# A change to a kernel

A Trainium2 kernel in Tile. Each change is traced through the code before it is run; then its result is given, and at the end why.

## The inputs

From the reference program:

~~~python
D_MODEL = 1024
BATCH = 1
SEQ = 256
DEPTH = 2
GRID_W = 64
CTX_LEN = 256
EPS = 1e-6
NEG_INF = -1e30
N_MOD = 6
D_FF = 4 * D_MODEL
ROPE_BASE = 10000.0
HY_WIDTH = D_MODEL // 2
HY_SHORT = 3
HY_EMB = 33
HY_BANDS = (HY_EMB - 1) // 2
HY_HIDDEN = 64
HY_TARGET = 1e-2
HY_FAST_PCT = 0.3
HY_SLOW_PCT = 1.5
HY_MIN_DECAY = -math.log(HY_TARGET) / HY_SLOW_PCT
HY_MAX_DECAY = -math.log(HY_TARGET) / HY_FAST_PCT
ATT_HEADS = 8
ATT_KV_HEADS = 2
ATT_GROUP = ATT_HEADS // ATT_KV_HEADS
HEAD_DIM = 64
ATT_WIDTH = ATT_HEADS * HEAD_DIM
KV_WIDTH = ATT_KV_HEADS * HEAD_DIM
WINDOW = 128
BLOCK = 128
EV_IN = 3 * HY_WIDTH + ATT_WIDTH + 2 * KV_WIDTH
EV_OUT = HY_WIDTH + ATT_WIDTH
RET_HEADS = 4
RET_DK = D_MODEL // RET_HEADS
RET_DV = 2 * RET_DK
RET_CHUNK = 128
RET_QK = RET_HEADS * RET_DK
RET_V = RET_HEADS * RET_DV
OD_IN = 2 * RET_QK + 3 * RET_V
OD_OUT = RET_V
N_EVEN = (DEPTH + 1) // 2
N_ODD = DEPTH // 2
kernel_name = 'hybrid_hyena_swa_retention_dit'
~~~

The reference program's inputs, by name, type and shape:

~~~text
x: float32 [1, 256, 1024]
c: float32 [1, 1024]
ctx: float32 [1, 256, 1024]
c_ctx: float32 [1024]
ada_w: float32 [2, 1024, 6144]
ada_b: float32 [2, 6144]
norm_mix_g: float32 [2, 1024]
norm_mlp_g: float32 [2, 1024]
mlp_w1: float32 [2, 1024, 4096]
mlp_w2: float32 [2, 4096, 1024]
ev_w_in: float32 [1, 1024, 2304]
ev_w_out: float32 [1, 1024, 1024]
hy_conv_w: float32 [1, 3, 1536]
hy_conv_b: float32 [1, 1536]
hy_w1: float32 [1, 33, 64]
hy_b1: float32 [1, 64]
hy_w2: float32 [1, 64, 64]
hy_b2: float32 [1, 64]
hy_w3: float32 [1, 64, 1024]
hy_freq: float32 [1, 64]
hy_decay: float32 [1, 2, 512]
hy_bias: float32 [1, 512]
attn_sink: float32 [1, 8]
od_w_in: float32 [1, 1024, 8192]
od_w_out: float32 [1, 2048, 1024]
ret_log_rate: float32 [1, 2, 4]
final_g: float32 [1024]
~~~

## The kernel

This version passes the check below. Parts that the changes do not touch are left out, as marked.

~~~python
import math
import numpy as np
import concourse.bass as bass
import concourse.tile as tile
from concourse import mybir
F32 = mybir.dt.float32
F32R = mybir.dt.float32r
BF16 = mybir.dt.bfloat16
AF = mybir.ActivationFunctionType
ALU = mybir.AluOpType
AX = mybir.AxisListType
P = 128
D = 1024
KT = 8
SEQ = 256
TOK = 512
D_FF = 4096
EPS = 1e-6
GRID_W = 64
HY = 512
NFREQ = 256
NEG = -1e30
TWO_PI = 2.0 * math.pi
MAGIC = 1.5 * 2.0**23
RET_HEADS = 4
PRIO = 400
NORM_PRIO = 700
START_PRIO = 2000
T2_MLP, T2_EVEN, T2_ODD = 8, 8, 6
EVEN_MORE = 1
SPREAD2 = 2
SH_A, SC_A, G_A, SH_M, SC_M, G_M = range(6)
PAR = {}
_n = 0
for _name, _w in (
    ("cc", 16), ("mix_g0", 8), ("mix_g1", 8), ("mlp_g0", 8), ("mlp_g1", 8), ("fin_g", 8),
    ("ada_b0", 48), ("ada_b1", 48), ("conv_w", 36), ("conv_b", 12),
    ("sink", 8), ("rate", 8), ("hy", 3),
):
    PAR[_name] = (_n, _n + _w)
    _n += _w
N_PAR = _n
CST = {}
_n = 0
for _name, _w in (("ident", 128), ("tneg", 2), ("wf", 2)):
    CST[_name] = (_n, _n + _w)
    _n += _w
N_CST = _n
def unit_list():
    u = []
    def a(name, kts, c0):
        u.append((name, tuple(kts), tuple(range(c0, c0 + 128))))
    def b(name, cols, js=range(4)):
        for j in js:
            u.append((name, (2 * j, 2 * j + 1), tuple(cols)))
    def mlp(layer):
        def w1(g):
            if g == 0:
                b(f"w1_{layer}", range(512))
            for m in range(4 if g == 0 else 0, 8):
                a(f"w1_{layer}", range(8), g * 1024 + m * 128)
        def w2(g):
            for m in range(8):
                a(f"w2_{layer}", range(8 * g, 8 * g + 8), m * 128)
# ... lines 65 to 70 left out
    def qcols(t):
        return [*range(iq + 64 * t, iq + 64 * t + 64), *range(iq + 64 * (4 + t), iq + 64 * (4 + t) + 64)]
    b("ev_in", [*range(ik, ik + 128), *range(iv, iv + 128), *qcols(0), *qcols(1)])
    for t in (2, 3):
        u.append(("ev_in", tuple(range(8)), tuple(qcols(t))))
    for i in range(4):
        a("ev_in", range(8), 512 + 128 * i)
# ... lines 78 to 94 left out
def od_out_units(u, hd):
    for mp in range(4):
        u.append(("od_out", tuple(range(4 * hd, 4 * hd + 4)), tuple(range(256 * mp, 256 * mp + 256))))
class Build:
    def __init__(self, tc, I, out, dbg=None):
        self.tc, self.nc, self.I, self.out, self.dbg = tc, tc.nc, I, out, dbg
        nc = self.nc
        self.V, self.S, self.G, self.PE = nc.vector, nc.scalar, nc.gpsimd, nc.tensor
        self.queue = []
        self.engines = {mybir.EngineType.PE, mybir.EngineType.Activation, mybir.EngineType.DVE}
        self.n_units = len(unit_list())
        self.unit_made = 0
    def dump(self, name, ap):
        if self.dbg is not None and name in self.dbg:
            self.nc.sync.dma_start(self.dbg[name], ap)
    def mm(self, o, lhsT, rhs, start, stop):
        return self.PE.matmul(o, lhsT=lhsT, rhs=rhs, start=start, stop=stop)
    def mm3(self, o, lhs, rhs, first, last):
        (lh, ll), (rh, rl) = lhs, rhs
        self.mm(o, lh, rh, first, False)
        self.mm(o, lh, rl, False, False)
        self.last_mm = self.mm(o, ll, rh, False, last).ins
    def tt(self, o, a, b, op, eng=None):
        (eng or self.V).tensor_tensor(o, a, b, op=op)
    def lo(self, o, x, hi, eng=None):
        self.tt(o, x, hi.bitcast(F32), ALU.subtract, eng)
    def psm(self):
        return self.ps.tile([P, 512], F32, tag="m", name="psm", bufs=3)
    def psa(self):
        return self.ps.tile([P, 512], F32, tag="a", name="psa", bufs=3)
    def four(self):
        return [self.psm(), self.psm(), self.psm(), self.psa()]
    def psd(self):
        return self.ps.tile([P, 512], F32, tag="d", name="psd", bufs=1)
    def psn(self):
        return self.ps.tile([P, 512], F32, tag="n", name="psn", bufs=1)
    def t2(self, n=512):
        return self.tmp2.tile([P, n], F32, tag="t2", name="t2", bufs=self.n_t2)
    def nq(self):
        return self.tmp.tile([P, 512], F32, tag="nq", name="nq", bufs=4)
    def raw(self, src):
        t = self.wp.tile([P, 1024], F32, tag="raw", name="raw", bufs=5)
        self.last_dma = self.nc.sync.dma_start(t, src).ins
        return t
    def unit_raw(self):
        src = self.raw(self.I["w"][self.unit_made])
        self.unit_made += 1
        return src
    def make_unit(self, src=None):
        with self.tc.high_priority(PRIO):
            src = src or self.unit_raw()
            hi = self.wp.tile([P, 1024], F32R, tag="wh", name="wh", bufs=3)
            lo = self.wp.tile([P, 1024], F32R, tag="wl", name="wl", bufs=3)
            self.S.copy(hi, src)
            self.lo(lo, src, hi)
        return hi, lo
    def make_ahead(self):
        if self.unit_made < self.n_units:
            self.queue.append(self.make_unit())
    def unit(self, ahead=2):
        while len(self.queue) < ahead and self.unit_made < self.n_units:
            self.queue.append(self.make_unit())
        return self.queue.pop(0)
    def ada_mm(self, ps, kt, j, n, rhs):
        self.PE.matmul(
            ps[32 * j : 32 * j + 32, 0:n], lhsT=self.csil[:, kt, :], rhs=rhs,
            start=kt == 0, stop=kt == 7, tile_position=(0, 32 * j),
        )
    def ada_out(self, layer, ps, n, runs):
        sb = self.tmp.tile([P, n], F32, tag="ad", name="ad", bufs=1)
        self.S.copy(sb, ps[:, 0:n])
        yield 1
        nb = n // P
        ps2 = ps
        for b in range(nb):
            self.PE.transpose(ps2[:, P * b : P * b + P], sb[:, P * b : P * b + P], self.ident)
        src = ps2[:, 0:n].rearrange("p (b j x) -> p j b x", b=nb, j=4)
        for vec, kt, nk, f in runs:
            nj = nk // nb
            m = self.mod[layer][:, vec, kt : kt + nk]
            p0 = PAR[f"ada_b{layer}"][0] + 8 * vec + kt
            bias = self.par[:, p0 : p0 + nk].rearrange("p (j b) -> p j b", b=nb).unsqueeze(3).to_broadcast([P, nj, nb, 2])
            self.tt(m.rearrange("p (j b) i -> p j b i", b=nb), src[:, f // nb : f // nb + nj, :, 0:2], bias, ALU.add)
            if vec in (SC_A, SC_M):
                g0 = PAR[("mix_g" if vec == SC_A else "mlp_g") + str(layer)][0] + kt
                g = self.par[:, g0 : g0 + nk].unsqueeze(2).to_broadcast([P, nk, 2])
                self.V.scalar_tensor_tensor(m, m, 1.0, g, op0=ALU.add, op1=ALU.mult)
    def ada_first(self, fg):
        raws = []
        for c in range(4):
            if c == 2:
                self.first_raw = self.unit_raw()
            raws.append(self.raw(self.I["ada0"][fg, c]))
            self.last_load = self.last_dma
        ps = self.psd() if fg % 2 == 0 else self.psa()
        for c in range(4):
            for h in range(2):
                for j in range(4):
                    self.ada_mm(ps, 2 * c + h, j, P, raws[c][:, 512 * h + P * j : 512 * h + P * j + P])
            if c < 3:
                yield 1
        for _ in self.ada_out(0, ps, P, [(SH_A, 2 * fg, 2, 0), (SC_A, 2 * fg, 2, 2)]):
            yield 1
        yield 1
    def ada(self, layer, *vecs):
        ps = self.psd()
        n = 256 * len(vecs)
        for kt in range(KT):
            raws = [self.raw(self.I["ada"][layer, v, kt]) for v in vecs]
            for j in range(4):
                c = j * n
                self.ada_mm(ps, kt, j, n, raws[c // 1024][:, c % 1024 : c % 1024 + n])
            if kt == KT - 1:
                for _ in self.ada_out(layer, ps, n, [(v, 0, 8, 8 * i) for i, v in enumerate(vecs)]):
                    pass
            yield
    def ada_v(self, layer, vec, n):
        acc = [self.tmp2.tile([P, 1024], F32, tag="ac", name="ac", bufs=2) for _ in range(n)]
        for kt in range(KT):
            src = self.raw(self.I["ada"][layer, vec, kt])
            for i, a in enumerate(acc):
                c = self.csil[:, kt, i : i + 1]
                if kt:
                    self.V.scalar_tensor_tensor(a, src, c, a, op0=ALU.mult, op1=ALU.add)
                else:
                    self.V.tensor_scalar(a, src, c, None, op0=ALU.mult)
            yield
        ps = self.psd()
        for j in range(4):
            for i, a in enumerate(acc):
                self.PE.matmul(
                    ps[32 * j : 32 * j + 32, 0:256], lhsT=self.sel[:, i], rhs=a[:, 256 * j : 256 * j + 256],
                    start=i == 0, stop=i == n - 1, tile_position=(0, 32 * j),
                )
        for _ in self.ada_out(layer, ps, 256, [(vec, 0, 8, 0)]):
            yield
    def more(self, n=1):
        for _ in range(n):
            while self.adas:
                try:
                    next(self.adas[0])
                    break
                except StopIteration:
                    self.adas.pop(0)
    def all_adas(self):
        while self.adas:
            self.more()
    def square(self, kt, g):
        sq = self.nq()
        self.S.activation(sq[:, g], self.res[:, kt, g], AF.Square)
        return sq
    def sums(self, T, n):
        acc = self.nq()
        g = slice(0, T)
        first = self.square(0, g)
        for kt in range(1, n):
            sq = self.square(kt, g)
            self.tt(acc[:, g], (first if kt == 1 else acc)[:, g], sq[:, g], ALU.add)
        return acc
    def rstd(self, acc, n, g, psr):
        rs = self.rstd_first(acc, n, g)
        self.across(rs, (g.stop - g.start) // P, psr[:, g], self.nq())
        return psr[:, g]
    def rstd_first(self, acc, n, g):
        return self.inv_sqrt(self.rstd_sums(self.rstd_parts(acc, n, g), g), (g.stop - g.start) // P, D)
    def rstd_parts(self, acc, n, g):
        for kt in range(n, KT - 1):
            sq = self.square(kt, g)
            self.tt(acc[:, g], acc[:, g], sq[:, g], ALU.add)
        return [acc] + ([self.square(KT - 1, g)] if n < KT else [])
    def rstd_sums(self, parts, g):
        nt = (g.stop - g.start) // P
        ps = self.psa()
        for i, x in enumerate(parts):
            for t in range(nt):
                ts = slice(g.start + t * P, g.start + t * P + P)
                self.mm(ps[:, 2 * t : 2 * t + 2], x[:, ts], self.ones[:, 0:2], i == 0 and t == 0, i == len(parts) - 1 and t == nt - 1)
        return ps[:, 0 : 2 * nt].rearrange("p (t x) -> p t x", x=2)[:, :, 0]
    def across(self, rs, n, ps, dg):
        self.mm(ps, self.ones, self.diagonal(rs, n, dg), True, True)
    def diagonal(self, rs, n, dg):
        dg = dg[:, : n * P]
        self.tt(
            dg.rearrange("p (t j) -> p t j", t=n),
            self.ident.unsqueeze(1).to_broadcast([P, n, P]),
            rs.unsqueeze(2).to_broadcast([P, n, P]), ALU.mult,
        )
        return dg
    def inv_sqrt(self, x, n, count, eps=EPS):
        V = self.V
        v, r, a = (self.small.tile([P, 4], F32, tag=f"nw{i}", name="nw")[:, :n] for i in range(3))
        self.S.activation(r, x, AF.Sqrt, bias=self.eps if eps else 0.0, scale=1.0 / count)
        V.tensor_scalar(v, x, 1.0 / count, eps, op0=ALU.mult, op1=ALU.add)
        V.reciprocal(r, r)
        V.scalar_tensor_tensor(a, r, -0.5, r, op0=ALU.mult, op1=ALU.mult)
        self.tt(a, a, v, ALU.mult)
        V.scalar_tensor_tensor(r, a, 1.5, r, op0=ALU.add, op1=ALU.mult)
        return r
    def modulated(self, layer, sh, sc, psr, h, kts, g):
        mod = self.mod[layer]
        parts = []
        for kt in kts:
            t = self.nq()
            for i in range(2):
                s = slice(max(g.start, SEQ * i), min(g.stop, SEQ * i + SEQ))
                if s.start < s.stop:
                    parts.append((kt, t, s, mod[:, sc, kt, i : i + 1], mod[:, sh, kt, i : i + 1]))
        for kt, t, s, a, b in parts:
            r = psr[:, s.start - g.start : s.stop - g.start]
            self.V.scalar_tensor_tensor(t[:, s], self.res[:, kt, s], a, r, op0=ALU.mult, op1=ALU.mult)
            self.last_act = self.S.activation(h[kt][0][:, s], t[:, s], AF.Identity, bias=b).ins
        for kt, t, s, a, b in parts:
            self.V.scalar_tensor_tensor(h[kt][1][:, s], t[:, s], b, h[kt][0][:, s].bitcast(F32), op0=ALU.add, op1=ALU.subtract)
    def norm(self, layer, sh, sc, h):
        lat = slice(0, SEQ)
        acc = self.sums(SEQ, 6)
        with self.tc.high_priority(NORM_PRIO):
            psr = self.rstd(acc, 6, lat, self.psn())
            for kt in range(0, KT, 2):
                self.modulated(layer, sh, sc, psr, h, (kt, kt + 1), lat)
    def norm_proj(self, layer, sh, sc, h, part):
        lat, ctx = slice(0, SEQ), slice(SEQ, TOK)
        acc, both, late = self.begun
        prio = lambda: self.tc.high_priority(NORM_PRIO)
        def mod(g, *kts):
            with prio():
                self.modulated(layer, sh, sc, both if g is lat else other, h, kts, g)
        with self.tc.manual_schedule(engines=self.engines):
# ... lines 323 to 329 left out
            with prio():
                dg = self.diagonal(self.inv_sqrt(sums, 2, D), 2, self.nq())
            self.make_ahead()
            part(1, lat, (0,))
# ... lines 334 to 351 left out
    def split(self, pool, tag, src, n):
        hi = pool.tile([P, n], F32R, tag=tag, name="hi")
        lo = pool.tile([P, n], F32R, tag=tag, name="lo")
        self.S.copy(hi, src)
        self.lo(lo, src, hi)
        return hi, lo
    def add_res(self, ps, layer, vec, m, g):
        for i in range(2):
            s = slice(max(g.start, SEQ * i), min(g.stop, SEQ * i + SEQ))
            if s.start < s.stop:
                r = self.res[:, m, s]
                self.V.scalar_tensor_tensor(r, ps[:, s], self.mod[layer][:, vec, m, i : i + 1], r, op0=ALU.mult, op1=ALU.add)
    def split_part(self, h, pss):
        us = {}
        def part(j, g, xs):
            if j not in us:
                us[j] = self.unit(1)
            wh, wl = us[j]
            for x in xs:
                kt = 2 * j + x
                for m in range(4):
                    c = x * 512 + m * 128
                    self.mm3(
                        pss[m][:, g], (wh[:, c : c + 128], wl[:, c : c + 128]), (h[kt][0][:, g], h[kt][1][:, g]),
                        kt == 0 and g.start == 0, kt == 7 and (g.stop == TOK or self.T == SEQ),
                    )
        return part
    def proj_k(self, h, pss, kts, first, last, u=None, x0=0, ms=range(4)):
        wh, wl = u or self.unit()
        for x, kt in enumerate(kts):
            for m in ms:
                c = (x + x0) * 512 + m * 128
                self.mm3(pss[m], (wh[:, c : c + 128], wl[:, c : c + 128]), h[kt], first and x == 0, last and x == len(kts) - 1)
    def proj_a(self, h, T, ps=None, u=None, g=None, kts=range(8)):
        ps = self.psm() if ps is None else ps
        wh, wl = u or self.unit()
        g = g or slice(0, T)
        for kt in kts:
            c = kt * 128
            self.mm3(ps[:, g], (wh[:, c : c + 128], wl[:, c : c + 128]), (h[kt][0][:, g], h[kt][1][:, g]), kt == 0, kt == 7)
        return ps
# ... lines 393 to 423 left out
    def mlp(self, layer, T, spread=0):
        tc = self.tc
        with tc.tile_pool(name=f"mlp{layer}", bufs=1, reuse_waits="tile") as pool:
# ... lines 427 to 437 left out
            def evac(g, m, ps):
                if m == 0:
                    hid[g] = [
                        (pool.tile([P, 4 * T], F32R, tag="hh", name="hh", bufs=4), pool.tile([P, 4 * T], F32R, tag="hl", name="hl", bufs=4))
# ... lines 442 to 464 left out
            def w2(g):
                hs = []
                for kt in range(8):
                    hh, hl = hid[g][kt // 4]
                    sl = slice((kt % 4) * T, (kt % 4) * T + T)
                    hs.append((hh[:, sl], hl[:, sl]))
                for m in range(6 if g == 3 else 8):
                    self.add_res(self.proj_a(hs, T), layer, G_M, m, slice(0, T))
                    self.more(SPREAD2)
                if g == 3:
                    self.all_adas()
                    self.tail(hs, T, layer, G_M, (6, 7))
# ... lines 477 to 481 left out
    def h_tiles(self, pool, T):
        h = []
        for i in range(2):
            hh = pool.tile([P, 4 * T], F32R, tag=f"hx{i}", name="hx")
            hl = pool.tile([P, 4 * T], F32R, tag=f"hy{i}", name="hy")
            h += [(hh[:, j * T : j * T + T], hl[:, j * T : j * T + T]) for j in range(4)]
        return h
    def sine(self, o, ps, n, par):
        V = self.V
# ... lines 491 to 493 left out
        V.tensor_scalar(a, ps, b, fr, op0=ALU.add, op1=ALU.mult)
# ... lines 495 to 499 left out
        c1 = 6.28125
        c2 = float(np.float32(np.round((TWO_PI - c1) * 2**21) / 2**21))
        c3 = float(np.float32(TWO_PI - c1 - c2))
        for c in (c1, c2, c3):
            V.scalar_tensor_tensor(a, k, -c, a, op0=ALU.mult, op1=ALU.add)
            yield
        lim = 3.1415925
        V.tensor_scalar(a, a, lim, -lim, op0=ALU.min, op1=ALU.max)
        self.S.activation(o, a, AF.Sin)
    def filter_loads(self, pool):
        nc, I = self.nc, self.I
        self.hp = pool.tile([64, 384], F32, tag="c2", name="hyp")
        nc.sync.dma_start(self.hp, I["hyp"])
        row = pool.tile([1, 1536], F32, tag="pt", name="row")
        nc.sync.dma_start(row, I["hyrow"])
        for i in range(4):
            nc.sync.dma_start(self.res[:, 2 * i : 2 * i + 2], I["x"][:, 2 * i : 2 * i + 2])
        w3 = pool.tile([64, 1024], F32, tag="pt", name="w3")
        nc.sync.dma_start(w3, I["w3"])
        self.filter_in = w3, row
    def start(self, pool, h):
        tc, nc, V, S = self.tc, self.nc, self.V, self.S
        hp, (w3, row) = self.hp, self.filter_in
        everything = slice(0, TOK)
        engines = {mybir.EngineType.PE, mybir.EngineType.Activation, mybir.EngineType.DVE}
        b1, b2, fr = (self.par[:64, PAR["hy"][0] + i : PAR["hy"][0] + i + 1] for i in range(3))
        t0 = CST["tneg"][0]
        hid = pool.tile([64, 512], F32, tag="c2", name="hid")
        dexp = pool.tile([P, 2, 2, 512], F32, tag="zt", name="dexp")
        ht = pool.tile([P, 2, 2, 512], F32, tag="zt", name="ht")
        def steps(g, n=99):
            for _ in range(n):
                if next(g, 0) == 0:
                    break
        with tc.manual_schedule(engines=engines):
            sq = {}
            def square(kt):
                sq[kt] = self.t2()
                S.activation(sq[kt], self.res[:, kt], AF.Square)
            def add(a, b, eng=None):
                self.tt(sq[a], sq[a], sq.pop(b), ALU.add, eng)
            def table(f):
                S.activation(self.small.tile([P, 4], F32, tag="pre", name="pre")[:, 0:1], self.eps, f)
# ... lines 543 to 552 left out
            for i in range(2):
                dec.append(self.psm())
                self.mm(dec[i], self.ones[0:1, :], row[:, 512 * i : 512 * i + 512], True, True)
            sine = self.sine(hid[:, 0:256], pm1[:64, :256], 256, (fr, b1))
# ... lines 557 to 584 left out
            def hts(t):
                psh = [self.psa(), self.psa()]
                for i in range(2):
                    self.mm(psh[i], hid[:, 256 + P * t : 384 + P * t], w3[:, 512 * i : 512 * i + 512], True, True)
                yield
                for i in range(2):
                    self.tt(ht[:, t, i], psh[i], dexp[:, t, i], ALU.mult)
            def exps(t):
                for i in range(2):
                    S.activation(dexp[:, t, i], dec[i], AF.Exp, scale=self.cst[:, t0 + t : t0 + t + 1])
            exps(0)
            steps(ada, 1)
            psr = self.psn()
            self.across(rs, 4, psr, self.t2())
            u = self.make_unit(self.first_raw)
            steps(ada, 1)
            exps(1)
            steps(ada)
            for fg in range(4):
# ... lines 604 to 615 left out
                if fg == 2:
                    acc = None
                    for i in range(4):
                        x = self.t2()
                        S.activation(x, ht[:, i // 2, i % 2], AF.Square)
                        if i:
# ... lines 622 to 624 left out
                    self.ht_sums = acc
                pk = lambda x, ms: self.proj_k(h, pss, ks[x : x + 1], fg == 0 and x == 0, fg == 3 and x == 1, u, x, ms)
                pk(0, range(4))
                if fg < 3:
                    v = self.make_unit(self.first_raw)
                pk(1, (0, 1))
                if fg < 3:
                    steps(ada, 2)
                pk(1, (2, 3))
                if fg < 3:
                    steps(ada)
                    u = v
        self.ht = ht
        return pss
    def filter_norm(self, pool):
        nc, V, S, G = self.nc, self.V, self.S, self.G
        ht = self.ht
        rs = self.inv_sqrt(self.rstd_sums([self.ht_sums], slice(0, 512)), 4, 1, 0.0)
        rn = pool.tile([P, 512], F32, tag="c2", name="rn")
        psr = self.psa()
        self.across(rs, 4, psr, self.t2())
        S.copy(rn, psr)
        bias = self.hybias = pool.tile([P, 512], F32, tag="c2", name="hybias")
        ps = self.psa()
        self.mm(ps, self.ones[0:1, :], self.filter_in[1][:, 1024:], True, True)
        S.copy(bias, ps)
        eo = self.eo = pool.tile([P, 2, 2, 512], F32, tag="zt", name="eo")
        self.tt(eo[:, 0], ht[:, :, 0], ht[:, :, 1], ALU.add)
        self.tt(eo[:, 1], ht[:, :, 0], ht[:, :, 1], ALU.subtract)
        self.rn = rn
    def filter(self, pool):
        nc, V, S = self.nc, self.V, self.S
        eo, rn, bias = self.eo, self.rn, self.hybias
        dft = self.dft_raw
        w0 = CST["wf"][0]
        self.hr = pool.tile([P, 2, 512], F32, tag="hr", name="hr")
        self.hi = pool.tile([P, 2, 512], F32, tag="hi", name="hi")
        self.hn = pool.tile([P, 512], F32, tag="hn", name="hn")
        def spec(o, tab, which, ft, real):
            ps = self.psa()
            for t in range(2):
                self.mm(ps, dft[:, tab, t, ft * 128 : ft * 128 + 128], eo[:, which, t], t == 0, t == 1)
            a = self.t2()
            self.tt(a, ps, rn, ALU.mult)
            if real:
                self.tt(a, a, bias, ALU.add)
            S.activation(o, a, AF.Copy, scale=self.cst[:, w0 + ft : w0 + ft + 1])
        for ft in range(2):
            spec(self.hr[:, ft], 0, 0, ft, True)
            spec(self.hi[:, ft], 1, 1, ft, False)
        V.memset(self.hi[0:1, 0, :], 0.0)
        spec(self.hn, 1, 0, 0, True)
        t = self.t2()
        S.copy(t[0:1, :], self.hn[0:1, :])
        S.copy(self.hn, self.hr[:, 0])
        S.copy(self.hn[0:1, :], t[0:1, :])
    def conv(self, ps, idx, u=None):
        w0, b0 = PAR["conv_w"][0], PAR["conv_b"][0]
        w = [self.par[:, w0 + 12 * j + idx : w0 + 12 * j + idx + 1] for j in range(3)]
        u = self.t2() if u is None else u
        self.S.activation(u, ps, AF.Identity, scale=w[1], bias=self.par[:, b0 + idx : b0 + idx + 1])
        pv = ps.rearrange("p (g t) -> p g t", g=2)
        uv = u.rearrange("p (g t) -> p g t", g=2)
        self.V.scalar_tensor_tensor(uv[:, :, 1:], pv[:, :, :-1], w[0], uv[:, :, 1:], op0=ALU.mult, op1=ALU.add)
        self.V.scalar_tensor_tensor(uv[:, :, :-1], pv[:, :, 1:], w[2], uv[:, :, :-1], op0=ALU.mult, op1=ALU.add)
        return u
    def rope2d(self, ps, pool):
        x = self.t2()
        self.S.copy(x, ps)
        sw = self.t2()
        lat = x[:, :SEQ]
        self.V.stream_shuffle(sw[:, :SEQ], lat, mask=[(i + 16) % 32 for i in range(32)])
        self.tt(sw[:, :SEQ], sw[:, :SEQ], self.rope[:, 1], ALU.mult)
        self.tt(lat, lat, self.rope[:, 0], ALU.mult)
        self.tt(lat, lat, sw[:, :SEQ], ALU.add)
        return self.split(pool, "c2", x, 512)
    def even(self):
        tc, nc, V, S, G, I = self.tc, self.nc, self.V, self.S, self.G, self.I
        with tc.tile_pool(name="even", bufs=1, reuse_waits="tile") as pool0:
            class Sized:
                bufs = {"c2": 10, "zt": 2, "x0": 1, "y": 4, "pt": 2}
                def tile(self, shape, dt, tag, name):
                    return pool0.tile(shape, dt, tag=tag, name=name, bufs=self.bufs.get(tag, 1))
            pool = Sized()
            self.tmp2, self.n_t2 = pool0, T2_EVEN
            self.rope = pool.tile([P, 2, SEQ], F32, tag="rope", name="rope")
            self.mask = pool.tile([P, 2, P], BF16, tag="mask", name="mask")
            self.identb = pool.tile([P, P], BF16, tag="identb", name="identb")
            self.dft_raw = pool.tile([P, 3, 2, 256], F32, tag="x0", name="dftraw")
            hy = [pool.tile([P, 2048], F32R, tag="y", name="hy") for _ in range(4)]
            cols = lambda kt: slice((kt % 4) * 512, (kt % 4) * 512 + 512)
            h = [(hy[2 * (kt // 4)][:, cols(kt)], hy[2 * (kt // 4) + 1][:, cols(kt)]) for kt in range(8)]
            everything = slice(0, TOK)
            self.filter_loads(pool)
            pss = self.start(pool, h)
            self.first_prio.close()
            with tc.issue_after(self.last_load):
                nc.sync.dma_start(self.dft_raw, I["dft"])
                nc.sync.dma_start(self.rope, I["rope2"])
                mask_f = self.t2(256)
                nc.sync.dma_start(mask_f, I["mask2"])
            V.tensor_copy(self.mask, mask_f.rearrange("p (a b) -> p a b", a=2))
            V.tensor_copy(self.identb, self.ident)
            pk, pv, pq0, pq1 = pss
            k = self.rope2d(pk, pool)
            q = [self.rope2d(pq0, pool)]
            vsb = self.t2()
            S.copy(vsb, pv)
            vz = [pool.tile([P, 4, P], F32R, tag=f"v{x}", name="v") for x in range(2)]
            pvt = self.psm()
            for t in range(4):
                self.PE.transpose(pvt[:, t * P : t * P + P], vsb[:, t * P : t * P + P], self.ident)
            pvt3 = pvt.rearrange("p (t c) -> p t c", t=4)
            S.copy(vz[0], pvt3)
            self.lo(vz[1], pvt3, vz[0])
            q.append(self.rope2d(pq1, pool))
            self.filter_norm(pool)
            self.filter(pool)
            dft = []
            for tab in range(3):
                th = pool.tile([P, 2, 256], F32R, tag=f"dh{tab}", name="dh")
                tl = pool.tile([P, 2, 256], F32R, tag=f"dl{tab}", name="dl")
                S.copy(th, self.dft_raw[:, tab])
                self.lo(tl, self.dft_raw[:, tab], th)
                dft.append((th, tl))
            zt = [pool.tile([P, 4, 512], F32R, tag="zt", name="zt") for _ in range(2)]
            x1 = {}
            x0 = None
            later = []
            def turn(i, z):
                pz = self.psm()
                for t in range(4):
                    self.PE.transpose(pz[:, t * P : t * P + P], z[:, t * P : t * P + P], self.ident)
                pz3 = pz.rearrange("p (t c) -> p t c", t=4)
                cs = slice(P * i, P * i + P)
                S.copy(zt[0][:, :, cs], pz3)
                self.lo(zt[1][:, :, cs], pz3, zt[0][:, :, cs])
            def item(n):
                nonlocal x0
                if n < 2:
                    q.append(self.rope2d(self.proj_a(h, TOK), pool))
                elif n < 10:
                    i = (n - 2) // 2
                    if n % 2 == 0:
                        x1[i] = self.conv(self.proj_a(h, TOK), 4 + i)
                        return
                    z = self.conv(self.proj_a(h, TOK), 8 + i)
                    self.tt(z, x1.pop(i), z, ALU.mult)
                    later.append(lambda: turn(i, z))
                else:
                    if x0 is None:
                        x0 = pool.tile([P, 4, 512], F32, tag="x0", name="x0")
                    self.conv(self.proj_a(h, TOK), n - 10, x0[:, n - 10])
            cat = [None] * 8
            heads = [self.attention(pool, t, u, k, vz, cat) for t in range(4) for u in range(2)]
            n_item = 0
            def items(n):
                nonlocal n_item
                for _ in range(n):
                    if n_item < 14:
                        before, later[:] = later[:], []
                        item(n_item)
                        for f in before:
                            f()
                        n_item += 1
                        self.more(EVEN_MORE)
            self.adas = [self.ada(0, G_A, SH_M), self.ada(0, SC_M)]
            self.qs = q
            with tc.manual_schedule(engines={mybir.EngineType.PE}):
                next(heads[0])
                items(1)
                for n in range(8):
                    next(heads[n])
                    items(1)
                    if n < 7:
                        next(heads[n + 1])
                    if n % 4 != 3:
                        items(1)
                    next(heads[n])
                items(14)
            S.activation(self.small.tile([P, 4], F32, tag="pre", name="pre"), self.last_sm, AF.Sqrt)
            Y = {}
            for g in range(2):
                yh = pool.tile([P, 2, 2, 512], F32R, tag="y", name="yh")
                yl = pool.tile([P, 2, 2, 512], F32R, tag="y", name="yl")
                Y[g] = (yh, yl)
                for ft in range(2):
                    fs = slice(ft * 128, ft * 128 + 128)
                    zz = []
                    for tab in range(2):
                        ps = self.psa()
                        for t in range(2):
                            self.mm3(ps, (dft[tab][0][:, t, fs], dft[tab][1][:, t, fs]), (zt[0][:, 2 * g + t], zt[1][:, 2 * g + t]), t == 0, t == 1)
                        zz.append(ps)
                    zr, zi = zz
                    hr, hi = self.hr[:, ft], self.hi[:, ft]
                    hr2 = hr if ft else self.hn
                    for ri, (a1, b1, a2, b2, op) in enumerate(((zr, hr, zi, hi, ALU.subtract), (zr, hi, zi, hr2, ALU.add))):
                        a, b = self.t2(), self.t2()
                        self.tt(a, a1, b1, ALU.mult)
                        self.tt(b, a2, b2, ALU.mult)
                        self.tt(a, a, b, op, self.G)
                        S.copy(yh[:, ft, ri], a)
                        self.lo(yl[:, ft, ri], a, yh[:, ft, ri])
            pss = [self.psm(), self.psm(), self.psm(), self.psd()]
            self.all_adas()
            for j in (2, 3):
                self.proj_k(cat, pss, (2 * j, 2 * j + 1), j == 2, False)
            ch = pool.tile([P, 4, 512], F32R, tag="zt", name="ch")
            cl = pool.tile([P, 4, 512], F32R, tag="zt", name="cl")
            for ct in range(4):
                ps = self.psa()
                cs = slice(ct * P, ct * P + P)
                for g in range(2):
                    n = 0
                    for ft in range(2):
                        for ri in range(2):
                            tab = dft[0 if ri == 0 else 2]
                            self.mm3(
                                ps[:, g * SEQ : g * SEQ + SEQ], (Y[g][0][:, ft, ri, cs], Y[g][1][:, ft, ri, cs]),
                                (tab[0][:, ft], tab[1][:, ft]), n == 0, n == 3,
                            )
                            n += 1
                u = self.t2()
                self.tt(u, ps, x0[:, ct], ALU.mult)
                S.copy(ch[:, ct], u)
                self.lo(cl[:, ct], u, ch[:, ct])
                cat[ct] = (ch[:, ct], cl[:, ct])
            for j in (0, 1):
                self.proj_k(cat, pss, (2 * j, 2 * j + 1), False, j == 1)
            for m in range(4):
                self.add_res(pss[m], 0, G_A, m, everything)
            self.add_res(self.proj_a(cat, TOK), 0, G_A, 4, everything)
            self.add_res(self.proj_a(cat, TOK), 0, G_A, 5, everything)
            self.tail(cat, TOK, 0, G_A, (6, 7))
    def attention(self, pool, t, u, k, vz, cat):
        V, S, G = self.V, self.S, self.G
        rows = slice(64 * u, 64 * u + 64)
        hd = 4 * u + t
        q = self.qs[t]
        qh, ql = q[0][rows], q[1][rows]
        kh, kl = k[0][rows], k[1][rows]
        s0 = PAR["sink"][0] + hd
        sink, nsink = self.par[:, s0 : s0 + 1], self.nsink[:, hd : hd + 1]
        mx, sm, nm, es = (self.small.tile([P, 4], F32, tag=f"at{i}", name="at") for i in range(4))
        e = []
        for x in range(3):
# ... lines 872 to 883 left out
            V.tensor_scalar(nm[:, xs], mx[:, xs], -0.125, nsink, op0=ALU.mult, op1=ALU.min)
            p = self.t2()
            for c in range(2 if x == 2 else 1):
                cs = slice(c * SEQ, c * SEQ + SEQ) if x == 2 else slice(0, 512)
                S.activation(p[:, cs], ps[:, cs], AF.Exp, bias=nm[:, x + c : x + c + 1], scale=0.125, accum_out=sm[:, x + c : x + c + 1])
            e.append(p)
        S.activation(es, nm, AF.Exp, bias=sink, scale=1.0)
        self.tt(sm, sm, es, ALU.add)
        V.reciprocal(sm, sm)
        self.last_sm = sm
        for x in range(3):
            for c in range(2 if x == 2 else 1):
                pc = e[x][:, c * SEQ : c * SEQ + SEQ] if x == 2 else e[x]
                V.tensor_scalar(pc, pc, sm[:, x + c : x + c + 1], None, op0=ALU.mult)
        yield
        pth = pool.tile([P, 6, SEQ], F32R, tag="pt", name="pth")
        ptl = pool.tile([P, 6, SEQ], F32R, tag="pt", name="ptl")
        for x in range(3):
            p = e[x]
            pt = self.psm() if x < 2 else self.psa()
            if x < 2:
                for kt in range(4):
                    self.PE.transpose(pt[:, kt * P : kt * P + P], p[:, kt * P : kt * P + P], self.ident)
                src = pt.rearrange("p (k c) -> p k c", k=4)
                dst = slice(0, 4), slice(x * P, x * P + P)
            else:
                for c in range(2):
                    for kt in range(2):
                        self.PE.transpose(pt[:, kt * SEQ + c * P : kt * SEQ + c * P + P], p[:, c * SEQ + kt * P : c * SEQ + kt * P + P], self.ident)
                src = pt.rearrange("p (k c) -> p k c", k=2)
                dst = slice(4, 6), slice(0, SEQ)
            S.copy(pth[:, dst[0], dst[1]], src)
            self.lo(ptl[:, dst[0], dst[1]], src, pth[:, dst[0], dst[1]])
        yield
        psv = self.psn()
        vh, vl = vz
        for kt in range(4):
            self.mm3(psv[:, 0:SEQ], (vh[:, kt], vl[:, kt]), (pth[:, kt], ptl[:, kt]), kt == 0, kt == 3)
        for kt in range(2):
            self.mm3(psv[:, SEQ:], (vh[:, 2 + kt], vl[:, 2 + kt]), (pth[:, 4 + kt], ptl[:, 4 + kt]), kt == 0, kt == 1)
        if u == 0:
            cat[4 + t] = tuple(pool.tile([P, 512], F32R, tag="c2", name="cat") for _ in range(2))
        hi, lo = cat[4 + t]
        S.copy(hi[rows], psv[rows])
        self.lo(lo[rows], psv[rows], hi[rows])
        yield
    def odd(self):
        tc, nc, V, S, G, I = self.tc, self.nc, self.V, self.S, self.G, self.I
        with tc.tile_pool(name="odd", bufs=1, reuse_waits="tile") as pool:
            self.tmp2, self.n_t2 = pool, T2_ODD
            h = self.h_tiles(pool, TOK)
            rope = pool.tile([P, 6, SEQ], F32, tag="rope", name="rope1")
            nc.sync.dma_start(rope, I["rope1"])
            diff = pool.tile([P, 2, 512], F32, tag="diff", name="diff")
            nc.sync.dma_start(diff, I["diff"])
            tri = pool.tile([P, 2, P], F32, tag="tri", name="tri")
            nc.sync.dma_start(tri, I["tri"])
            lg = pool.tile([P, 8], F32, tag="lg", name="lg")
# ... lines 942 to 947 left out
            def rot(dst, x, c, s, sign):
                pc = self.t2().rearrange("p (a b) -> p a b", a=2)
                pn = self.t2().rearrange("p (a b) -> p a b", a=2)
                cb = rope[:, c].unsqueeze(1).to_broadcast([P, 2, SEQ])
                sb = rope[:, s].unsqueeze(1).to_broadcast([P, 2, SEQ])
                self.tt(pc, x, cb, ALU.mult)
                self.tt(pn, x, sb, ALU.mult)
                for d, sg in zip(dst, sign):
                    a, b = (ALU.subtract, ALU.add) if sg > 0 else (ALU.add, ALU.subtract)
                    self.tt(d[:, 0], pc[:, 0], pn[:, 1], a)
                    self.tt(d[:, 1], pc[:, 1], pn[:, 0], b)
            def heads_qk(hd):
# ... lines 960 to 967 left out
                qh = pool.tile([P, 2, 2, SEQ], F32R, tag="qh", name="qh")
                ql = pool.tile([P, 2, 2, SEQ], F32R, tag="ql", name="ql")
                k = [
                    (pool.tile([P, 2, TOK], F32R, tag=f"kh{d}", name="kh"), pool.tile([P, 2, TOK], F32R, tag=f"kl{d}", name="kl"))
                    for d in range(2)
                ]
                pair = lambda: self.t2().rearrange("p (a b) -> p a b", a=2)
                def put(hi, lo, x):
                    S.copy(hi, x)
                    self.lo(lo, x, hi)
# ... lines 978 to 990 left out
            def values():
# ... lines 992 to 1000 left out
                vh = pool.tile([P, 4, 512], F32R, tag="vh", name="vh")
                vl = pool.tile([P, 4, 512], F32R, tag="vl", name="vl")
# ... lines 1003 to 1006 left out
            def scores(hd, q, k):
                out = []
                for d in range(2):
                    E = self.t2()
# ... lines 1011 to 1018 left out
                    sh = pool.tile([P, 896], F32R, tag=f"sh{d}", name="sh")
                    sl = pool.tile([P, 896], F32R, tag=f"sl{d}", name="sl")
# ... lines 1021 to 1035 left out
            def gates():
                sg = pool.tile([P, 2, 2, 512], F32, tag="sg", name="sg")
# ... lines 1038 to 1054 left out
            def outs(s, v, sg):
                for t in range(2):
                    ss = self.small.tile([P, 4], F32, tag="ss", name="ss")[:, :2]
# ... lines 1058 to 1070 left out
            def yt(sg):
                yh = pool.tile([P, 4, SEQ], F32R, tag="yh", name="yth", bufs=2)
                yl = pool.tile([P, 4, SEQ], F32R, tag="yl", name="ytl", bufs=2)
                for t in range(2):
                    ps = self.psa()
                    for b in range(4):
                        self.PE.transpose(ps[:, b * P : b * P + P], sg[:, 0, t, b * P : b * P + P], self.ident)
                    src = ps.rearrange("p (b c) -> p b c", b=4)
                    ts = slice(t * P, t * P + P)
                    S.copy(yh[:, :, ts], src)
                    self.lo(yl[:, :, ts], src, yh[:, :, ts])
                return yh, yl
            def od_out(y):
                for mp in range(4):
                    wh, wl = self.unit()
                    ps = self.psa()
                    for x in range(2):
                        for b in range(4):
                            c = b * 256 + x * 128
                            self.mm3(ps[:, x * SEQ : x * SEQ + SEQ], (wh[:, c : c + 128], wl[:, c : c + 128]), (y[0][:, b], y[1][:, b]), b == 0, b == 3)
                    for x in range(2):
                        m = 2 * mp + x
                        r = self.res[:, m, :SEQ]
                        V.scalar_tensor_tensor(r, ps[:, x * SEQ : x * SEQ + SEQ], self.mod[1][:, G_A, m, 0:1], r, op0=ALU.mult, op1=ALU.add)
# ... lines 1095 to 1127 left out
    def run(self, stop=None):
        tc, nc, V, S, G, I = self.tc, self.nc, self.V, self.S, self.G, self.I
        from contextlib import ExitStack
        with ExitStack() as es:
            self.keep = es.enter_context(tc.tile_pool(name="keep", bufs=1))
            self.small = es.enter_context(tc.tile_pool(name="small", bufs=2))
            self.tmp = es.enter_context(tc.tile_pool(name="tmp", bufs=1))
            self.wp = es.enter_context(tc.tile_pool(name="wp", bufs=3))
            self.ps = es.enter_context(tc.tile_pool(name="ps", bufs=4, space=bass.MemoryType.PSUM))
# ... lines 1137 to 1139 left out
            self.par = keep.tile([P, N_PAR], F32, tag="par", name="par")
            nc.sync.dma_start(self.par, I["par"])
            self.cst = keep.tile([P, N_CST], F32, tag="cst", name="cst")
            nc.sync.dma_start(self.cst, I["cst"])
            self.ident = self.cst[:, CST["ident"][0] : CST["ident"][1]]
            self.res = keep.tile([P, KT, TOK], F32, tag="res", name="res")
            self.ones = keep.tile([P, P], F32, tag="ones", name="ones")
            V.memset(self.ones, 1.0)
            self.eps = keep.tile([P, 1], F32, tag="eps", name="eps")
            V.memset(self.eps, EPS)
            self.csil = keep.tile([P, KT, 32], F32, tag="csil", name="csil")
            V.memset(self.csil, 0.0)
            self.sel = keep.tile([P, 2, 32], F32, tag="sel", name="sel")
# ... lines 1153 to 1155 left out
            self.nsink = keep.tile([P, 8], F32, tag="nsink", name="nsink")
            s0 = PAR["sink"][0]
            V.tensor_scalar(self.nsink, self.par[:, s0 : s0 + 8], -1.0, None, op0=ALU.mult)
            self.mod = [keep.tile([P, 6, KT, 2], F32, tag=f"mod{i}", name="mod") for i in range(2)]
# ... lines 1160 to 1174 left out
    def final(self):
        lat = slice(0, SEQ)
        psr = self.rstd(self.sums(SEQ, 6), 6, lat, self.psn())
        f0 = PAR["fin_g"][0]
        for kt in range(KT):
            t = self.nq()
            self.V.scalar_tensor_tensor(t[:, lat], self.res[:, kt, lat], self.par[:, f0 + kt : f0 + kt + 1], psr, op0=ALU.mult, op1=ALU.mult)
            self.nc.sync.dma_start(self.out[:, kt], t[:, lat])
# ... lines 1183 to 1201 left out
    tt = (np.arange(256, dtype=f4) / f4(256))[:, None]
# ... lines 1203 to 1225 left out
def arrange(a):
    f = {}
    def feat(v):
        return np.asarray(v).reshape(-1, P).T
# ... lines 1230 to 1236 left out
    def put(name, v):
        par[:, PAR[name][0] : PAR[name][1]] = v
# ... lines 1239 to 1246 left out
    put("sink", np.tile(a["attn_sink"], (P, 1)))
    put("rate", np.tile(a["ret_log_rate"][0].reshape(1, 8), (P, 1)))
# ... lines 1249 to 1279 left out
def kernel(**inputs):
# ... lines 1281 to 1284 left out
    I = {
        n: nc.dram_tensor(f"in_{n}", v.shape, mybir.dt.from_np(v.dtype), kind="ExternalInput").ap()
        for n, v in arrays.items()
    }
    out = nc.dram_tensor("out", (P, KT, SEQ), F32, kind="ExternalOutput").ap()
# ... lines 1290 to 1295 left out
~~~

## The check

Each version is built for the chip and then run in the instruction-level simulator with its race detector on. The run must end, and the outputs must be finite and agree with the reference within bounds. A version can fail by a data race, a semaphore race, a deadlock, NaN or inf, wrong values, a read of memory that it has not written, or a refusal by the build. The simulator fills memory that was never written with NaN and refuses most reads of bytes that still belong to an earlier tile. Tile gives a tile its slot at its first write; tiles of one tag take their slots in the order in which the code first writes them, while other ready work may be reordered; a deadlock over slots is found when the kernel is built. The race detector takes semaphore waits and drains, with what follows from them, as order. Queue order serves between TensorE's matmuls and transposes, except in the row-tile case below; on another engine it does not order a compute instruction's write after an earlier compute instruction's read, whatever the distance. It also counts as data races, when nothing orders them, two engines on one PSUM bank and 32-partition quadrant, reads included; two matmuls from different row tiles of one tiling mode into one bank and quadrant; and two Pool instructions in which different Q7 cores both read or both write the same 16 partitions, the cores being counted from each operand's start partition. A wait on an engine's compute instruction covers its earlier compute instructions. Most reads of SBUF or PSUM bytes last written under another tensor's name are refused, padding included.

## Change 1, to the kernel above

~~~diff
--- before.py
+++ after.py
@@ -28,6 +28,7 @@
 START_PRIO = 2000
 T2_MLP, T2_EVEN, T2_ODD = 8, 8, 6
 EVEN_MORE = 1
+FILL_T = 3
 SPREAD2 = 2
 SH_A, SC_A, G_A, SH_M, SC_M, G_M = range(6)
 PAR = {}
@@ -206,7 +207,7 @@
                 self.ada_mm(ps, kt, j, n, raws[c // 1024][:, c % 1024 : c % 1024 + n])
             if kt == KT - 1:
                 for _ in self.ada_out(layer, ps, n, [(v, 0, 8, 8 * i) for i, v in enumerate(vecs)]):
-                    pass
+                    yield
             yield
     def ada_v(self, layer, vec, n):
         acc = [self.tmp2.tile([P, 1024], F32, tag="ac", name="ac", bufs=2) for _ in range(n)]
@@ -640,18 +641,19 @@
         nc, V, S, G = self.nc, self.V, self.S, self.G
         ht = self.ht
         rs = self.inv_sqrt(self.rstd_sums([self.ht_sums], slice(0, 512)), 4, 1, 0.0)
+        yield 1
         rn = pool.tile([P, 512], F32, tag="c2", name="rn")
         psr = self.psa()
         self.across(rs, 4, psr, self.t2())
         S.copy(rn, psr)
-        bias = self.hybias = pool.tile([P, 512], F32, tag="c2", name="hybias")
+        bias = pool.tile([P, 512], F32, tag="c2", name="hybias")
         ps = self.psa()
         self.mm(ps, self.ones[0:1, :], self.filter_in[1][:, 1024:], True, True)
         S.copy(bias, ps)
-        eo = self.eo = pool.tile([P, 2, 2, 512], F32, tag="zt", name="eo")
+        eo = pool.tile([P, 2, 2, 512], F32, tag="zt", name="eo")
         self.tt(eo[:, 0], ht[:, :, 0], ht[:, :, 1], ALU.add)
         self.tt(eo[:, 1], ht[:, :, 0], ht[:, :, 1], ALU.subtract)
-        self.rn = rn
+        self.eo, self.rn, self.hybias = eo, rn, bias
     def filter(self, pool):
         nc, V, S = self.nc, self.V, self.S
         eo, rn, bias = self.eo, self.rn, self.hybias
@@ -672,6 +674,8 @@
         for ft in range(2):
             spec(self.hr[:, ft], 0, 0, ft, True)
             spec(self.hi[:, ft], 1, 1, ft, False)
+            if ft == 0:
+                yield 1
         V.memset(self.hi[0:1, 0, :], 0.0)
         spec(self.hn, 1, 0, 0, True)
         t = self.t2()
@@ -726,32 +730,15 @@
             V.tensor_copy(self.mask, mask_f.rearrange("p (a b) -> p a b", a=2))
             V.tensor_copy(self.identb, self.ident)
             pk, pv, pq0, pq1 = pss
-            k = self.rope2d(pk, pool)
-            q = [self.rope2d(pq0, pool)]
-            vsb = self.t2()
-            S.copy(vsb, pv)
+            q = [None] * 4
+            self.qs = q
+            zt, x1, x0, cat = [], {}, None, [None] * 8
             vz = [pool.tile([P, 4, P], F32R, tag=f"v{x}", name="v") for x in range(2)]
-            pvt = self.psm()
-            for t in range(4):
-                self.PE.transpose(pvt[:, t * P : t * P + P], vsb[:, t * P : t * P + P], self.ident)
-            pvt3 = pvt.rearrange("p (t c) -> p t c", t=4)
-            S.copy(vz[0], pvt3)
-            self.lo(vz[1], pvt3, vz[0])
-            q.append(self.rope2d(pq1, pool))
-            self.filter_norm(pool)
-            self.filter(pool)
             dft = []
-            for tab in range(3):
-                th = pool.tile([P, 2, 256], F32R, tag=f"dh{tab}", name="dh")
-                tl = pool.tile([P, 2, 256], F32R, tag=f"dl{tab}", name="dl")
-                S.copy(th, self.dft_raw[:, tab])
-                self.lo(tl, self.dft_raw[:, tab], th)
-                dft.append((th, tl))
-            zt = [pool.tile([P, 4, 512], F32R, tag="zt", name="zt") for _ in range(2)]
-            x1 = {}
-            x0 = None
             later = []
             def turn(i, z):
+                if not zt:
+                    zt.extend(pool.tile([P, 4, 512], F32R, tag="zt", name="zt") for _ in range(2))
                 pz = self.psm()
                 for t in range(4):
                     self.PE.transpose(pz[:, t * P : t * P + P], z[:, t * P : t * P + P], self.ident)
@@ -761,47 +748,66 @@
                 self.lo(zt[1][:, :, cs], pz3, zt[0][:, :, cs])
             def item(n):
                 nonlocal x0
+                before, later[:] = later[:], []
                 if n < 2:
-                    q.append(self.rope2d(self.proj_a(h, TOK), pool))
+                    q[2 + n] = self.rope2d(self.proj_a(h, TOK, self.psd() if n == 0 else None), pool)
                 elif n < 10:
                     i = (n - 2) // 2
+                    c = self.conv(self.proj_a(h, TOK), (8 if n % 2 else 4) + i)
                     if n % 2 == 0:
-                        x1[i] = self.conv(self.proj_a(h, TOK), 4 + i)
-                        return
-                    z = self.conv(self.proj_a(h, TOK), 8 + i)
-                    self.tt(z, x1.pop(i), z, ALU.mult)
-                    later.append(lambda: turn(i, z))
+                        x1[i] = c
+                    else:
+                        self.tt(c, x1.pop(i), c, ALU.mult)
+                        later.append(lambda: turn(i, c))
                 else:
                     if x0 is None:
                         x0 = pool.tile([P, 4, 512], F32, tag="x0", name="x0")
                     self.conv(self.proj_a(h, TOK), n - 10, x0[:, n - 10])
-            cat = [None] * 8
-            heads = [self.attention(pool, t, u, k, vz, cat) for t in range(4) for u in range(2)]
-            n_item = 0
-            def items(n):
-                nonlocal n_item
-                for _ in range(n):
-                    if n_item < 14:
-                        before, later[:] = later[:], []
-                        item(n_item)
-                        for f in before:
-                            f()
-                        n_item += 1
-                        self.more(EVEN_MORE)
+                for f in before:
+                    f()
             self.adas = [self.ada(0, G_A, SH_M), self.ada(0, SC_M)]
-            self.qs = q
             with tc.manual_schedule(engines={mybir.EngineType.PE}):
+                item(0)
+                k = self.rope2d(pk, pool)
+                vsb = self.t2()
+                S.copy(vsb, pv)
+                q[0] = self.rope2d(pq0, pool)
+                pvt = self.psm()
+                for t in range(4):
+                    self.PE.transpose(pvt[:, t * P : t * P + P], vsb[:, t * P : t * P + P], self.ident)
+                pvt3 = pvt.rearrange("p (t c) -> p t c", t=4)
+                S.copy(vz[0], pvt3)
+                self.lo(vz[1], pvt3, vz[0])
+                q[1] = self.rope2d(pq1, pool)
+                norm = self.filter_norm(pool)
+                next(norm)
+                heads = [self.attention(pool, t, u, k, vz, cat) for t in range(4) for u in range(2)]
                 next(heads[0])
-                items(1)
+                item(1)
+                next(norm, 0)
+                spec = self.filter(pool)
+                def tables():
+                    for tab in range(3):
+                        th = pool.tile([P, 2, 256], F32R, tag=f"dh{tab}", name="dh")
+                        tl = pool.tile([P, 2, 256], F32R, tag=f"dl{tab}", name="dl")
+                        S.copy(th, self.dft_raw[:, tab])
+                        self.lo(tl, self.dft_raw[:, tab], th)
+                        dft.append((th, tl))
+                fill = [lambda: next(spec), lambda: item(2), lambda: next(spec, 0)] + [lambda n=n: item(n) for n in range(3, 14)]
+                fill.insert(FILL_T, tables)
+                def slot(n=1):
+                    for _ in range(n):
+                        if fill:
+                            fill.pop(0)()
+                            self.more(EVEN_MORE)
                 for n in range(8):
                     next(heads[n])
-                    items(1)
+                    slot()
                     if n < 7:
                         next(heads[n + 1])
-                    if n % 4 != 3:
-                        items(1)
+                    slot()
                     next(heads[n])
-                items(14)
+                slot(20)
             S.activation(self.small.tile([P, 4], F32, tag="pre", name="pre"), self.last_sm, AF.Sqrt)
             Y = {}
             for g in range(2):
~~~

### Trace

1. Hunks in order.
- `FILL_T = 3`: a list index.
- `ada`: `pass` becomes `yield` inside the `ada_out` loop; tag "d" (one bank) and "ad" are held one call longer.
- `filter_norm`: a `yield 1` after `inv_sqrt`; `eo`, `rn` and `hybias` are assigned at the end. Tags "a", "t2", "c2", "zt".
- `filter`: a `yield 1` after the `ft == 0` specs.
- `even`, first part: `q` becomes a list of four; `zt` starts empty; the k, q0, v, q1, norm, filter and table code is moved out.
- `turn`: creates the `zt` tiles at its first call.
- `item`: runs `later` itself; `q[2 + n]`; item 0 uses `psd`.
- Inside `manual_schedule(engines={PE})`: item 0, k, v, q0, q1, first half of the norm, `heads[0]`, item 1, rest of the norm, then a `fill` list popped by `slot`.

2. Names first. Does `filter` read `self.eo`, `self.rn` and `self.hybias` before they are set? It is a generator, so its body starts at the first `next(spec)`, popped by the first `slot()`. `next(norm, 0)` has by then run `filter_norm` to its last line, which sets all three. Closed. `k` and `q[0]` exist before `next(heads[0])`, and `self.qs = q` is the same list that items 0 and 1 fill. Attention's `vz` tiles are created before their copies, and read only in the third phase. Closed.

3. Banks around item 0. `start` returns `pss`; its making is not printed, but `pk, pv, pq0, pq1` are four tiles and `four()` gives three of "m" and one of "a". With three "m" banks occupied, item 0 takes `self.psd()`. The earlier users of "d" are `ada_first` tiles, evacuated through `ada_out` in `start`. `more` is first called in a `slot`, after q2's `S.copy(x, ps)` stands in the code. No circle here.

4. The `ada` yield. At kt 7, `ada_out` now yields after `S.copy(sb, ...)`; the transposes back into `ps2` come at the next `more`. The second `ada` asks for `psd` only when the first generator has ended, since `more` works on `self.adas[0]`. `self.all_adas()` stands after `pss = [..., self.psd()]`, as the unchanged lines do, and the "d" tile there gets its slot only at its first write, in `proj_k`, after `all_adas`. Nothing found.

5. Tags "zt" and "x0". "zt" has two slots: `dexp`, `ht`, then `eo` takes `dexp`'s. `fill` after the insert is: spec first half, item 2, spec second half, tables, items 3 to 13. Item 3 appends the first `turn`, run by item 4, after `eo`'s readers stand in the code. `dft_raw` is read by the tables at place 3, ahead of item 10, the first writer of `x0`. Both orders hold.

6. Tag "c2", ten slots by `"c2": 10`. `rope2d` ends in `self.split(pool, "c2", x, 512)`, two tiles per call. Which tiles are first written in which order? `hyp` and `hid` come first and have their last readers in `start`. Then, in the new code:
- item 0: q2 hi, lo (2)
- k hi, lo (4)
- q0 hi, lo (6)
- q1 hi, lo (8)
- item 1: q3 hi, lo (10)
- `next(norm, 0)`: `rn` (11), `hybias` (12).

Before the change the order was k, q0, q1 (6), `rn`, `hybias` (8), q2 (10), q3, so only q3 had to wait, and what it waited for was the end of the filter, which needed nothing of q3.

7. Question: who frees a slot for `rn`? `k` is read by all eight heads. q1, q2 and q3 are read by heads with t = 1, 2, 3. q0 is read through `q = self.qs[t]` by `heads[0]` (t 0, u 0, rows 0-63) and `heads[1]` (t 0, u 1, rows 64-127). The lines of the scores are left out, but `qh, ql = q[0][rows], q[1][rows]` are taken in the first phase of each head. So the earliest release is q0's two tiles, after the first phase of `heads[1]`. `S.copy(rn, psr)` and `S.copy(bias, ps)` wait for it.

8. Where does `heads[1]` begin on TensorE? The block holds `manual_schedule` for PE, so PE keeps the code's order. After `item(1)`:
- `next(norm, 0)`: `across` into `psr` (tag "a"), then the bias matmul into `ps` (tag "a").
- loop n = 0: `next(heads[0])`, transposes, whose x = 2 tile is `self.psa()`.
- `slot()`: `next(spec)`, that is `spec(self.hr[:, 0], ...)` and `spec(self.hi[:, 0], ...)`, each with its own `psa`.
- only then `next(heads[1])`.

9. Tag "a" has `bufs=3`. `psr` occupies one bank until `S.copy(rn, psr)`, which lacks a slot. The bias tile occupies a second until `S.copy(bias, ps)`, which lacks one too. The third serves the x = 2 transposes of `heads[0]`. That one does come free: `pth` and `ptl` want the two "pt" slots, of `row` and `w3`; `row`'s last reader is the bias matmul, already issued, and `w3` is done in `start`. The copies to `pth` and `ptl` need nothing of "c2".

10. First `spec`: its matmuls take that third bank, reading `dft_raw` and `eo`, which do not depend on `rn`. Its only reader is `self.tt(a, ps, rn, ALU.mult)`, which needs `rn` written. So the bank stays held. Second `spec`: the matmul wants a fourth "a" bank; all three holders wait on `rn` or `hybias`. PE stops there.

11. Can ACT or DVE break the circle by reordering? They are not under the manual schedule, but no order of theirs gives `rn` a slot: all ten tiles ahead still have readers further on, on PE, beyond the blocked matmul. Could `rn` be first written ahead of q3? Tiles of a tag are first written in code order, and item 1 stands before `next(norm, 0)`. Were q3 to lie behind `rn`, the count would close at ten, but the code does not put it there. The circle is: `rn` needs q0 released, q0 needs `heads[1]` scores, those need PE past the second `spec`, that needs an "a" bank, and the bank needs `rn`.

12. Remaining places, briefly. `self.more` in `slot` comes after the fill entry, so no `ada` step precedes the blocked matmul. Operands are unchanged: `V` and `S` read PSUM, the matmuls write it. In the merged `item`, `self.tt(c, x1.pop(i), c, ALU.mult)` reads x1 written by the preceding even item. None of these comes earlier.

13. Weighing: the slot cycle over "c2" and "a" lies on every schedule that keeps PE's code order, and it is met while the kernel is built, before any value or race could show. The left-out lines of `attention` would have to avoid reading q0 in `heads[1]` to undo it, which the printed `qh, ql` line speaks against. The forecast is a deadlock found by the build.

Verdict before the run: it deadlocks (chance of passing: 5 in 100).

### Result

The version deadlocked.

~~~text
DeadlockException: Deadlock detected!
Tile raw_1004 (needed by I-1005, InstDMACopy from kernel.py::138) is waiting for a slot of tag 'raw' (without tag= or offset=, a tile's tag is its name) of pool 'wp' (bufs=5); all of that tag's slots are held by raw_1002, raw_839, raw_841, raw_923, raw_925.
Tile rn_786 (needed by I-791, InstTensorCopy from kernel.py::648) is waiting for a slot of tag 'c2' of pool 'even' (bufs=10); all of that tag's slots are held by hi_643, hi_654, hi_667, hi_685, hi_782, lo_644, lo_655, lo_668, lo_686, lo_783.
Tile psa_832 (needed by I-833, InstMatmult from kernel.py::112) is waiting for a slot of tag 'a' of pool 'ps' (bufs=3); all of that tag's slots are held by psa_787, psa_793, psa_825.
If the tiles on a line above must be live at the same time, raise bufs= for their tag or give some of them another tag.
  line 1296, in kernel: with tile.TileContext(nc, schedule_with_timeline_sim=True) as tc:
~~~

## Trying a fix

Steps 6 to 11 found it: rn_786 waits behind the ten "c2" tiles hi_643 to lo_783, and psa_832 behind psa_787, psa_793 and psa_825. Likely raw_1004 only follows. The repair must give rn and hybias slots nine and ten, so q3's split has to come after them.

~~~diff
--- before.py
+++ after.py
@@ -784,6 +784,6 @@
                 heads = [self.attention(pool, t, u, k, vz, cat) for t in range(4) for u in range(2)]
                 next(heads[0])
+                next(norm, 0)
                 item(1)
-                next(norm, 0)
                 spec = self.filter(pool)
                 def tables():
~~~

With q2, k, q0 and q1 ahead, rn and hybias make ten, so the banks of psr, bias and both specs drain. q3 then waits for q0, released after the first phase of heads[1], which needs nothing of q3. Meanwhile q3's x holds one of eight "t2" slots. The cat tiles follow as rn, hybias, q1, q2 and q3 are released. The risk is a later cycle over "t2" or "raw", or a race hidden so far. Chance of passing: 77 in 100.

The patched version passed the check.

The run confirms that the new order builds and passes with ten "c2" slots; the patched version was not run on a chip. It cures the fault: both `S.copy` calls get slots without q3. "The repair must give rn and hybias slots nine and ten" is too strong: another tag, or more `bufs` if SBUF has room, could serve too. Given up is `item(1)` as PE work ahead of the norm's `across`. The forecast's first phase of `heads[1]` rests partly on left-out lines.

## Why change 1 failed

The rule is the check's: tiles of one tag are first written in code order, and each needs a slot at that write. A tile over the count is safe only if the release can be reached without it; here that asks it of PE, kept in code order by `manual_schedule`. Before the change order protected these lines: `rn` and `hybias` came after three pairs and before q2 and q3, and the filter's end needed nothing of q3.

On a chip. The build stops while the instructions are being ordered, so no program exists and nothing reaches a chip.

The trace in hindsight. The forecast was right. Steps 6 to 10 decided it: the count of ten "c2" tiles ahead of `rn`, the release of q0 only in `heads[1]`, and the three "a" banks. Step 11 named the order that would close the count at ten, and the patched version, which has that order, passed. Step 7 rested in part on the left-out score lines of `attention`, and step 3 on the unseen making of `pss`; the ten listed holders agree with step 7. No second fault showed.

To carry over. When work is moved so that tiles of a shared tag are first written in a new order, list that order against `bufs`, and for the first tile over the count find the instruction that frees a slot and ask whether everything that must run before it, including what stands ahead of it on an engine kept in code order, can run without that tile.
